# A change to a kernel

A Trainium2 kernel in raw Bass. Each change is traced through the code before it is run; then its result is given, and at the end why.

## The inputs

From the reference program:

~~~python
D_MODEL = 1024
BATCH = 1
SEQ = 2048
DEPTH = 1
DEC_BATCH = 8
DEC_SEQ = 1
PAST_LEN = 2048
PAGE_SIZE = 128
HEAD_DIM_A = 64
N_HEADS_A = D_MODEL // 128
N_KV_A = N_HEADS_A // 4
GROUP_A = N_HEADS_A // N_KV_A
WIDTH_A = N_HEADS_A * HEAD_DIM_A
WINDOW = 128
BLOCK_Q = 128
ROT_DIM = HEAD_DIM_A // 4
ROPE_THETA = 500000.0
HEAD_DIM_B = 128
N_HEADS_B = D_MODEL // 256
WIDTH_B = N_HEADS_B * HEAD_DIM_B
CHUNK_B = 64
EPS = 1e-6
PROJ_SIZES = [WIDTH_A, N_KV_A * HEAD_DIM_A, N_KV_A * HEAD_DIM_A, WIDTH_A,
              WIDTH_B, WIDTH_B, WIDTH_B, WIDTH_B]
D_IN = sum(PROJ_SIZES)
SPLIT_POINTS = [int(s) for s in np.cumsum(PROJ_SIZES)[:-1]]
kernel_name = 'hybrid_swa_sink_hgrn2_gated_merge_adaln_step'
_drawn_inputs = setup_inputs
def setup_inputs(seed: int = 0) -> dict:
    key = jax.random.key(seed)
    ks = jax.random.split(key, 24)
    f32 = jnp.float32
    nrm = lambda k, shape, s: jax.random.normal(k, shape, f32) * s
    D = D_MODEL
    return {
        'x_prompt': nrm(ks[0], (BATCH, SEQ, D), 1.0),
        'x_sample': nrm(ks[1], (DEC_BATCH, DEC_SEQ, D), 1.0),
        'cache_win_k': nrm(ks[2], (DEPTH, DEC_BATCH, WINDOW, N_KV_A, HEAD_DIM_A), 1.0),
        'cache_win_v': nrm(ks[3], (DEPTH, DEC_BATCH, WINDOW, N_KV_A, HEAD_DIM_A), 1.0),
        'state_hgrn': nrm(ks[4], (DEPTH, DEC_BATCH, N_HEADS_B, HEAD_DIM_B, HEAD_DIM_B), 0.3),
        'c_prompt': nrm(ks[5], (BATCH, D), 1.0),
        'c_sample': nrm(ks[6], (DEC_BATCH, D), 1.0),
        'w_ada': nrm(ks[7], (DEPTH, D, 3 * D), 0.5 * D ** -0.5),
        'b_ada': nrm(ks[8], (DEPTH, 3 * D), 0.02),
        'norm_g': 1.0 + nrm(ks[9], (DEPTH, D), 0.05),
        'w_in': nrm(ks[10], (DEPTH, D, D_IN), D ** -0.5),
        'q_norm_g': 1.0 + nrm(ks[11], (DEPTH, HEAD_DIM_A), 0.05),
        'k_norm_g': 1.0 + nrm(ks[12], (DEPTH, HEAD_DIM_A), 0.05),
        'sinks': nrm(ks[13], (DEPTH, N_HEADS_A), 0.5),
        'lb_logits': nrm(ks[14], (DEPTH + 1, WIDTH_B), 0.5),
        'o_norm_g': 1.0 + nrm(ks[15], (DEPTH, HEAD_DIM_B), 0.05),
        'w_merge': nrm(ks[16], (DEPTH, D, 2 * D), D ** -0.5),
        'b_merge': nrm(ks[17], (DEPTH, 2 * D), 0.1),
        'w_proj_a': nrm(ks[18], (DEPTH, WIDTH_A, D), WIDTH_A ** -0.5),
        'w_proj_b': nrm(ks[19], (DEPTH, WIDTH_B, D), WIDTH_B ** -0.5),
        'w_out': nrm(ks[20], (DEPTH, D, D), D ** -0.5),
    }
def setup_inputs(seed=0):
    import zlib
    import numpy as np
    out = dict(_drawn_inputs(seed))
    spreads = {}
    factors = {'q_norm_g': 27.185, 'sinks': 200.0, 'o_norm_g': 5.297, 'b_merge': 6.126}
    for name, (base, spread) in spreads.items():
        noise = np.random.default_rng([zlib.crc32(name.encode()), seed]).standard_normal(out[name].shape)
        drawn = base * np.exp(spread * noise) if base else spread * noise
        out[name] = __import__('jax').numpy.asarray(drawn.astype(out[name].dtype))
    for name, factor in factors.items():
        out[name] = (out[name] * factor).astype(out[name].dtype)
    return out
~~~

## The kernel

This version passes the check below. Parts that the changes do not touch are left out, as marked.

~~~python
import numpy as np
import concourse.bass as bass
from concourse import mybir
from contextlib import ExitStack
F32, F32R, I32, U8 = mybir.dt.float32, mybir.dt.float32r, mybir.dt.int32, mybir.dt.uint8
ALU, ACT, AX = mybir.AluOpType, mybir.ActivationFunctionType, mybir.AxisListType
D, SEQ, NS = 1024, 2048, 8
TB, NIT = 512, 4
P, KT, NT = 128, D // 128, TB // 128
HB = 4
DH, G, M4 = 64, 2, 4
EPS = 1e-6
NEG = -1e30
C_QA, C_KA, C_VA, C_ZA, C_QB, C_FB, C_IB, C_ZB = 0, 512, 640, 768, 1280, 1792, 2304, 2816
V_ADA, V_NG, V_BM, V_LB0, V_LB1, V_OG, NV = 0, 24, 32, 48, 52, 56, 57
def _merges():
    out = [(c, j) for j in range(4) for c in ("ga", "gb")]
    for j in range(8):
        out += [("pa", j), ("pb", j)] + ([("ga", j + 2), ("gb", j + 2)] if 1 < j < 6 else [])
    return out
UNITS = ([("B", t) for t in range(NT)] + [("A", t) for t in range(NT)] + [("za", m) for m in range(4)]
         + [("f", h) for h in range(4)] + [("qb", h) for h in range(4)] + [("ib", t) for t in range(NT)] + [("zb", h) for h in range(4)]
         + _merges()
         + [(o, t) for o in ("o0", "o1") for t in range(NT)])
NU = len(UNITS)
UIX = {u: n for n, u in enumerate(UNITS)}
OUT_COLS = {"o0": (0, 4), "o1": (4, 4)}
BLOCKS = ([("q", 3), ("k", 0), ("v", 0)] + [("q", m) for m in range(3)] + [("za", m) for m in range(4)]
# ... lines 29 to 31 left out
NB = len(BLOCKS)
BIX = {u: n for n, u in enumerate(BLOCKS)}
NSLOT, NRAW = 6, 3
SLOT = [n % NSLOT for n in range(22)] + [4, 5, 2, 3]
SLOT[18:22] = [0, 1, 2, 3]
SLOT += [n % NSLOT for n in range(24)] + list(range(8))
def unit_blocks(u):
    kind, j = UNITS[u]
    if kind == "A":
        return [BIX[("q", m)] for m in range(3)]
    if kind == "B":
        return [BIX[("q", 3)], BIX[("k", 0)], BIX[("v", 0)]]
    if kind == "ib":
        return [BIX[("ib", h)] for h in range(4)]
    if kind in OUT_COLS:
        c, n = OUT_COLS[kind]
        return [BIX[("out", c + i)] for i in range(n)]
    return [BIX[("pa" if kind == "pb" else kind, j)]]
FIRST_UNIT, FINAL_UNIT = {}, {}
for _u in range(NU):
    for _b in unit_blocks(_u):
        FIRST_UNIT.setdefault(_b, _u)
        FINAL_UNIT[_b] = _u
GROUPS = {0: [["q3", "k0", "v0"], ["q0", "q1", "q2"], ["za0", "za1", "za2", "za3"], ["f0", "f1", "f2", "f3"],
              ["qb0", "qb1", "qb2", "qb3"], ["ib0", "ib1", "ib2", "ib3"], ["zb0", "zb1", "zb2", "zb3"],
              ["ga0", "gb0", "ga1", "gb1"], ["ga2", "gb2", "ga3", "gb3"], ["ga4", "gb4", "ga5", "gb5"],
              ["ga6", "gb6", "ga7", "gb7"]],
          1: [["pa0", "pa1"], ["pa2", "pa3"], ["pa4", "pa5"], ["pa6", "pa7"],
              ["out0", "out1", "out2", "out3"], ["out4", "out5", "out6", "out7"]]}
GROUPS = {it: [[BIX[(n[:-1], int(n[-1]))] for n in g] for g in gs] for it, gs in GROUPS.items()}
EARLY = {BIX[n]: v for n, v in {("q", 3): .5, ("k", 0): .5, ("v", 0): 1, ("q", 0): 2, ("q", 1): 2.5,
                                ("q", 2): 3}.items()}
OUT_AT = (56.5, 57.5, 58, 59.5, 60.5, 61, 61.5, 62.5)
SPOT, HOLDER, ATTACH, BURST_AT = [], [], {}, {}
COST = {"A": 3, "B": 3, "pa": 2, "pb": 2}
BEGIN = [0]
for _u in range(NIT * NU):
    BEGIN.append(BEGIN[-1] + COST.get(UNITS[_u % NU][0], 4))
IDEAL, _due = [0] * (NIT * NB), []
for _n in reversed(range(NIT * NB)):
    _t = BEGIN[NU * (_n // NB) + FIRST_UNIT[_n % NB]] - 7
    _due.append(min([_t] + [_t_ - 2.75 for _t_ in _due[-1:]]))
    IDEAL[_n] = max([_u for _u in range(NIT * NU) if BEGIN[_u + 1] <= _due[-1]] + [0])
_holder, _prev = {}, -1
for _n in range(NIT * NB):
    _it, _b = divmod(_n, NB)
    kind, j = BLOCKS[_b]
    if SLOT[_b] >= NSLOT:
        _holder[SLOT[_b]] = _it * NU + UIX[("pa", 7)]
    _spot = max([SPOT[-1] if SPOT else -1, _n - NRAW if _n < 8 else -1, _holder.get(SLOT[_b], -1),
                 int(IDEAL[_n]) if _n >= 8 else -1])
    if _n - NRAW in BURST_AT and _n >= 8:
        _spot = max(_spot, int(BURST_AT[_n - NRAW] + .5))
    assert _spot < _it * NU + FIRST_UNIT[_b], (_n, _spot)
    SPOT.append(_spot)
    HOLDER.append(_holder.get(SLOT[_b], -1))
    ATTACH.setdefault(_spot, []).append(_n)
    _holder[SLOT[_b]] = _it * NU + FINAL_UNIT[_b]
    if (_n, _b) in [(_n, b) for g in GROUPS.get(_it, []) for b in g]:
        _prev = max(_prev + .5, _spot + 1, NU + 29.5 if _it else 0)
        if _n in EARLY:
            _prev = EARLY[_n]
        if kind == "out":
            _prev = NU + OUT_AT[j]
        BURST_AT[_n] = _prev
        assert kind in ("q", "k", "v", "out") or _prev < _it * NU + FIRST_UNIT[_b] + (1 if _n in EARLY else 0), (_n, _prev)
SIDE, USES, BANK, PARTS = {}, {b: [] for b in ("XA", "XB", "XC", "XD")}, {}, {}
def put(it, u, hf, task, a, bank=None, key=None):
    SIDE.setdefault((it, u, hf), []).append((task, a, bank, key or (it, task, a)))
for _t in range(NT):
    BANK[(-1, "xT", _t)] = "XB" if _t % 2 else "XA"
    USES[BANK[(-1, "xT", _t)]].append((-1, "xT", _t))
SAMPLE_SLOT = {}
S_AT, PV_AT = (19, 22, 25, 27, 30, 32, 35, 37), (24, 29, 34, 39)
BAND = 160
def at_half(it, n, *rest):
    put(it, n // 2, n % 2, *rest)
put(0, 0, 0, "xturn", 2)
put(0, 0, 1, "xturn", 3)
for it in range(NIT):
    if it == 0:
        put(0, 3, 0, "gm", 0, "XA")
        put(0, 4, 1, "late", 0)
        put(0, 8, 0, "gb", 0, "XB")
        put(0, 8, 1, "gS", 0, "XC")
        put(0, 30, 0, "srow", 0)
    if it < 2:
        for _n, _g in enumerate(GROUPS[it]):
            for _b in _g:
                _s = BURST_AT[it * NB + _b] - it * NU
                put(it, int(_s), int(2 * _s) % 2, "bu", _b, "XD", (it, "sg", _n))
            SAMPLE_SLOT[(it, _n)] = _s
    put(it, 2 if it else 20, 0, "at0", 0)
    for _t in range(NT):
        put(it, 2 + _t, 0, "qtB", _t, "XB" if _t % 2 else "XA")
        put(it, 6 + _t, 0, "qtA", _t, "XB" if _t % 2 else "XA")
    put(it, 3, 1, "rsk", 0)
    put(it, 5, 1, "kt", 0, "XA")
    put(it, 7, 1, "rsq", 0)
    for _n in range(8):
        at_half(it, S_AT[_n], "S", _n, "XA")
        at_half(it, S_AT[_n] + 1, "norm", _n)
    for _t in range(NT):
        at_half(it, PV_AT[_t], "PVa", _t, "XA")
        at_half(it, PV_AT[_t], "PV", _t, "XB")
    if it == 0:
        put(0, 20, 0, "dg", 3, "XA", (0, "dg", 0))
    else:
        for _h in range(HB):
            put(it, 17 + _h, 0, "dg", _h, "XC", (it, "dg", 0))
    for _l in range(7):
        at_half(it, 42 + 2 * _l, "level", _l, "XA" if _l % 2 else "XB")
    for _t in range(NT):
        put(it, 28 + _t, 0, "KT", _t, "XC")
        put(it, 28 + _t, 1, "o", _t, "XB")
# ... lines 147 to 151 left out
        for _n, _t in enumerate((2, 3, 0, 1)):
# ... lines 153 to 159 left out
        for _n in range(11):
# ... lines 161 to 167 left out
    if it == 1:
        for _b in range(NS):
            put(1, _b + 1, 0, "vB", _b, "XD")
            put(1, _b + 2, 0, "so", _b, "XC", (1, "so", 0))
        put(1, 10, 1, "srms", 0)
        put(1, 11, 1, "soss", 0, "XC")
        for _n in range(6):
# ... lines 175 to 179 left out
for it in range(NIT):
    for u in range(NU):
        for hf in (0, 1):
            for _task, _a, _bank, _key in SIDE.get((it, u, hf), []):
                if _bank:
                    if _key not in BANK:
                        BANK[_key] = _bank
                        USES[_bank].append(_key)
                    PARTS.setdefault(_key, []).append((_task, _a))
USE = {key: n for b in USES for n, key in enumerate(USES[b])}
AFTER_SCORES = {UIX[("f", 0)]: (UIX[("f", 0)], 1), UIX[("f", 1)]: (UIX[("f", 1)], 1), UIX[("f", 3)]: (UIX[("f", 3)] + 1, 0)}
SUMMED = {a: n + 1 for n, a in enumerate((2, 3, 6, 7, 8, 9, 10))}
TH = {(c, j): j for c in ("za", "f", "zb") for j in range(4)}
TH.update({(c, j): (4, 6, 0, 2, 0, 2, 0, 2)[j] + (c == "gb") for j in range(8) for c in ("ga", "gb")})
TH_PREV, _last = {}, {}
for _it in range(NIT):
    for _u in UNITS:
        if _u in TH:
            if TH[_u] in _last:
                TH_PREV[(_it,) + _u] = _last[TH[_u]]
            _last[TH[_u]] = (_it,) + _u
SEMS = (["D0_full", "D1_full", "D0_free", "D1_free"] + [f"X{c}_{w}" for c in "ABCD" for w in ("full", "free")]
        + [f"w_in{n}" for n in range(NRAW)] + ["w_hi", "w_lo", "burst", "th_full", "kk", "sq", "ssq", "qa", "k_sc",
           "lvl", "dgp", "at0", "smax", "p_exp", "p_norm", "kst", "on", "yf", "yh", "yl", "y7f", "y7h", "y7l", "x_in0", "x_in1", "xst", "rstd",
           "xn", "h_hi", "h_lo", "grow", "s_rows", "s_th", "s_sq8", "s_sc", "s_exp", "s_p", "ckv", "s_oT",
# ... lines 205 to 209 left out
def h_tiles(it, t):
    return 8 + 4 * it + t + 1 if it >= 0 else 2 * t + 2
class Eng:
    def __init__(self, eng, own, sems):
        self.e, self.own, self.sems = eng, own, sems
        self.n, self.seen, self.at = {}, {}, None
    def wait_ge(self, name, n):
        if n > self.seen.get(name, 0):
            self.e.wait_ge(self.sems[name], n)
            self.seen[name] = n
    def done(self, ins, name=None, at=None, by=1):
        name = name or self.own
        self.n[name] = self.n.get(name, 0) + by
        ins.then_inc(self.sems[name], by)
        self.at = (name, at or self.n[name])
    def settle(self):
        self.wait_ge(*self.at)
    def unit_full(self, it, u):
        self.wait_ge(f"D{u % 2}_full", (it * NU + u) // 2 + 1)
    def unit_left(self, it, kind, j):
        u = UIX[(kind, j)]
        self.wait_ge(f"D{u % 2}_free", (it * NU + u) // 2 + 1)
    def leave(self, ins, it, u):
        self.done(ins, f"D{u % 2}_free", (it * NU + u) // 2 + 1)
    def full(self, *key):
        self.wait_ge(f"{BANK[key]}_full", USE[key] + 1)
    def freed(self, *key):
        self.wait_ge(f"{BANK[key]}_free", USE[key] + 1)
    def free(self, ins, *key):
        self.done(ins, f"{BANK[key]}_free", USE[key] + 1)
def build(nc, A, O):
    ctx = ExitStack()
    with ctx:
        def sb(name, shape, dt=F32):
            return ctx.enter_context(nc.sbuf_tensor(name, shape, dt))
# ... lines 245 to 265 left out
        w_raw = sb("w_raw", [P, NRAW, KT, P])
        s_st, wide_w = [], []
        for n in ("hi", "lo"):
            first = ExitStack()
            first.enter_context(nc.sbuf_tensor(f"six_{n}", [P, NSLOT * KT * P], F32))
            half = first.enter_context(nc.sbuf_tensor(f"s_st_{n}", [P, NS // 2, HB * P], F32))
# ... lines 272 to 279 left out
        AT = R1[:, :].rearrange("p (h n) -> p h n", h=HB)
# ... lines 281 to 284 left out
        PT = R23[:, M4 * BAND:3 * M4 * BAND].rearrange("p (g m k) -> p g m k", g=G, m=M4)
# ... lines 286 to 291 left out
        kst = sb("kst_t", [P, HB, P])
        hS, yS = sb("hS_or_yS", [P, KT, 32]), sb("cT_or_ab", [P, KT, 32])
        srow = sb("srow", [P, TB])
        first = ExitStack()
        rowsS = first.enter_context(nc.sbuf_tensor("rowsS", [8, 1280], F32))
        first.close()
        rowsR = sb("rows_r", [104, 1280], F32R)
        qkS, vS, ibS = rowsS[:, 0:640], rowsS[:, 640:768], rowsS[:, 768:1280]
# ... lines 300 to 306 left out
        vrow, selbc = kst[0:NV, 0], kst[:, 1]
        first = ExitStack()
        sza = first.enter_context(nc.sbuf_tensor("silu_za", [P, 4, TB], F32))
        ibtok = first.enter_context(nc.sbuf_tensor("ibtok", [P, NT, HB * P], F32))
        vr = ibtok[:, 0:3, :].rearrange("p j (t c) -> p j t c", c=P)
        first.close()
        first = ExitStack()
        xr = first.enter_context(nc.sbuf_tensor("xr", [P, NT, D], F32))
        first.close()
        yb_hi, yb_lo = sb("yb_hi_t", [P, 4, TB], F32R), sb("yb_lo_t", [P, 4, TB], F32R)
        first = ExitStack()
        qq = first.enter_context(nc.sbuf_tensor("qq", [P, HB, TB], F32))
        ff = first.enter_context(nc.sbuf_tensor("ff", [P, HB, TB], F32))
        kk = first.enter_context(nc.sbuf_tensor("kk", [P, HB, TB], F32))
        qT = first.enter_context(nc.sbuf_tensor("qT_or_szb", [P, M4, TB], F32))
        first.close()
        szb = qT
        y_hi, y_lo = sb("y_hi_t", [P, KT, TB], F32R), sb("y_lo_t", [P, KT, TB], F32R)
        def thx(kind, j):
            n = TH[(kind, j)]
            return th[:, n, :] if n < 4 else (R2, R3)[n // 2 - 2][:, TB * (n % 2):TB * (n % 2) + TB]
        def f32(ap):
            return ap.bitcast(F32)
        esel = sb("esel", [P, NS], F32R)
        sm = sb("sm", [P, 688])
        def small(n, start=[0]):
            a = sm[:, start[0]:start[0] + n]
            start[0] += n
            return a
# ... lines 336 to 344 left out
        def part(n, start=[0]):
            a = sS[:, start[0]:start[0] + n]
            start[0] += n
            return a
# ... lines 349 to 357 left out
        for b, w in (("D0", 512), ("D1", 512), ("XA", 1024), ("XB", 1024), ("XC", 512), ("XD", 512)):
            pb[b] = ctx.enter_context(nc.psum_tensor(f"ps_{b}", [P, w], F32))
        XA, XB, XC, XD = (pb[b] for b in ("XA", "XB", "XC", "XD"))
        S = {n: ctx.enter_context(nc.semaphore("s_" + n)) for n in SEMS}
        def flat(t, n):
            return t.rearrange("p h n -> p (h n)")[:, 0:n]
# ... lines 364 to 367 left out
        mod_rows = ada[0]
        cT = yS
        xs_row = R3[0:8, :]
        bg = R1[:, D:2 * D]
        lm_in = acc[:, 0:80]
        w_in, w_merge = A["w_in"][0], A["w_merge"][0]
        w_pa, w_pb, w_out = A["w_proj_a"][0], A["w_proj_b"][0], A["w_out"][0]
        x, xs = A["x_prompt"][0], A["x_sample"][:, 0, :]
        def block_dmas(n):
            kind, j = BLOCKS[n % NB]
            dst = w_raw[:, n % NRAW]
            if kind in ("q", "za"):
                c = (C_QA if kind == "q" else C_ZA) + DH * j
                return [(dst[:, :, DH * g:DH * g + DH],
                         w_in[:, c + 256 * g:c + 256 * g + DH].rearrange("(k p) c -> p k c", p=P))
                        for g in range(G)]
            if kind == "pa":
                cs = slice(P * j, P * j + P)
                return [(dst[DH * g:DH * g + DH, 0:4, :],
                         w_pa[256 * g:256 * g + 256, cs].rearrange("(m p) c -> p m c", p=DH))
                        for g in range(G)] + [(dst[:, 4:8, :],
                                               w_pb[:, cs].rearrange("(h p) c -> p h c", p=P))]
            base = {"f": C_FB, "qb": C_QB, "k": C_KA, "v": C_VA, "ib": C_IB, "zb": C_ZB}
            src, c0 = ((w_in, base[kind] + P * j) if kind in base else
                       (w_out, P * j) if kind == "out" else (w_merge, P * j + (D if kind == "gb" else 0)))
            return [(dst, src[:, c0:c0 + P].rearrange("(k p) c -> p k c", p=P))]
        came, _c = [], [0] * NRAW
        for n in range(NIT * NB):
            _c[n % NRAW] += 16 * len(block_dmas(n))
            came.append(_c[n % NRAW])
        bursts = {}
        for it in (0, 1):
            for g in GROUPS[it]:
                for b in g[:-1]:
                    bursts[it * NB + b] = ("burst", sum(w[0] == "burst" for w in bursts.values()) + 1)
                bursts[it * NB + g[-1]] = ("XD_full", USE[(it, "sg", GROUPS[it].index(g))] + 1)
        blk = ctx.enter_context(nc.Block())
        @blk.sync
        def _(sp):
            s = Eng(sp, "none", S)
            def load(dst, src, name, **kw):
                s.done(sp.dma_start(dst, src, **kw), name, by=16)
            load(ident[:, :], A["c_ident"], "p_load0")
            load(misc[:, :], A["c_misc"], "p_load0")
            load(R2[0:8, :], A["c_sample"], "p_load0")
            load(R2[8:9, :], A["c_prompt"], "p_load0")
            def ada_load(k, h):
                load(ada[k].rearrange("p (s h n) -> p s h n", s=2, h=2)[:, :, h],
                     A["w_ada"][0, P * k:P * k + P, 0:2 * D].rearrange("p (s h n) -> p s h n", s=2, h=2)[:, :, h], f"ada{KT * h + k}")
            for t in range(NT):
                load(x_p[t], x[P * t:P * t + P, :], ("x_in0", "x_in1", "p_x2", "p_x3")[t])
            load(xs_row, xs, "p_load1")
            for r0, r1, n in ((V_ADA, V_NG, "b_ada"), (V_NG, V_BM, "norm_g"), (V_BM, V_LB0, "b_merge"),
                              (V_LB0, V_OG, "lb_logits")):
                load(vrow[r0:r1], A[n].rearrange("a (r c) -> (a r) c", c=P), "p_load1")
            load(vrow[V_OG:NV], A["o_norm_g"], "p_load1")
            for k in range(KT):
                ada_load(k, 0)
            def weights(n):
                if n >= NRAW:
                    s.wait_ge("w_lo", n - NRAW + 1)
                    if n - NRAW in bursts:
                        s.wait_ge(*bursts[n - NRAW])
                for dst, src in block_dmas(n):
                    load(dst, src, f"w_in{n % NRAW}")
            def x_tile(it, t):
                load(x_t[:, t % 2], x[(it + 1) * TB + P * t:(it + 1) * TB + P * t + P, :], f"x_in{t % 2}")
# ... lines 435 to 562 left out
        def _(pe):
            mm, tr = nc.tensor.matmul, nc.tensor.transpose
            s = Eng(pe, "none", S)
            s.wait_ge("p_load0", 64)
# ... lines 567 to 570 left out
            def ada_half(h):
                for p in range(4):
                    for k in (2 * p, 2 * p + 1):
                        s.wait_ge(f"ada{KT * h + k}", 16)
                    for n, b in (((0, "D0"), (2, "XC")), ((1, "D1"), (3, "XD")))[h]:
                        for k in (2 * p, 2 * p + 1):
                            r = slice(32 * (k % 4), 32 * (k % 4) + 32)
                            ins = mm(pb[b][r, :], cT[:, k, :], ada[k][:, 512 * n:512 * n + 512], start=k < 4, stop=k >= 4)
                    s.done(ins, "p_mod")
            def turn_rows(h):
                bank, c = ((pb["D0"], 0), (XC, P))[h]
                for i in range(8):
                    n = 4 * h + i % 4 + 8 * (i // 4)
                    ins = mm(bank[:, c + 9 * i:c + 9 * i + 9], mod_rows[:, P * n:P * n + P], sel, start=True, stop=True)
                s.done(ins, "p_T")
            s.wait_ge("p_load1", 16 * 6)
            s.done(tr(XD[:, 0:NV], vrow, ident[0:NV, 0:NV]), "p_T")
            ada_half(0)
            def x_turn(it, t, src):
                key = (it, "xT", t)
                bank = pb[BANK[key]]
                s.wait_ge(f"{BANK[key]}_free", USE[key])
                s.wait_ge("xn", 4 * (it + 1) + t + 1)
                for k in range(KT):
                    ins = tr(bank[:, P * k:P * k + P], src[:, P * k:P * k + P], ident[:, :])
                s.done(ins, f"{BANK[key]}_full")
# ... lines 597 to 606 left out
            def dense(it, u, hf_):
                kind, j = UNITS[u]
                blocks = unit_blocks(u)
                bank = pb[f"D{u % 2}"]
                s0, nb = SLOT[blocks[0]], len(blocks)
                if hf_ == 0:
                    s.wait_ge(f"D{u % 2}_free", (it * NU + u) // 2)
                    s.wait_ge("w_lo", it * NB + blocks[-1] + 1)
                    if it and u < NT:
                        s.wait_ge("h_lo", h_tiles(it - 1, u))
                    if (kind, j) == ("pa", 0):
                        s.wait_ge("yl", 16 * it + 4)
                    if (kind, j) == ("pb", 0):
                        s.wait_ge("yl", 16 * it + 8)
                hi, lo, k0, nk = h_hi, h_lo, 0, KT
                if kind == "pa":
                    hi, lo, nk = ya_hi, ya_lo, 4
                elif kind == "pb":
                    hi, lo, k0, nk = yb_hi, yb_lo, 4, 4
                elif kind in OUT_COLS:
                    hi, lo = y_hi, y_lo
                if it == 0 and u < NT:
                    s.wait_ge("h_lo", (1, 3, 2, 4, 5, 6, 7, 8)[2 * u + hf_])
                for k in range(hf_ * nk // 2, (hf_ + 1) * nk // 2):
# ... lines 631 to 634 left out
                    for r, (w, a) in enumerate(((w_hi, hi), (w_hi, lo), (w_lo, hi))):
                        go, end = (k == 0 and r == 0), (k == nk - 1 and r == 2)
                        if kind in ("A", "B", "ib", *OUT_COLS):
                            ins = mm(bank[:, 0:P * nb].rearrange("p (n c) -> p n c", c=P), a[:, k, P * j:P * j + P],
                                     w[:, s0:s0 + nb, k, :], start=go, stop=end)
                        else:
                            ins = mm(bank[:, :], w[:, s0, k0 + k, :], a[:, k, :], start=go, stop=end)
                if hf_:
                    s.done(ins, f"D{u % 2}_full")
            def side(it, task, a, key):
# ... lines 645 to 647 left out
                if task == "xturn":
                    x_turn(-1, a, x_p[a])
                    return
                if key not in USE:
                    return
                b = BANK[key]
                bank = pb[b]
                if PARTS[key][0] == (task, a):
                    s.wait_ge(f"{b}_free", USE[key])
                if task == "PVa":
                    return
                if task == "gm":
                    for p in range(4):
                        s.wait_ge(f"gw{p}", 16)
                        for n in range(2):
                            for k in (2 * p, 2 * p + 1):
                                r = slice(32 * (k % 4), 32 * (k % 4) + 32)
                                ins = mm(bank[r, 512 * n:512 * n + 512], cT[:, k, :],
                                         gate_w[p][:, k % 2, 512 * n:512 * n + 512], start=k < 4, stop=k >= 4)
                elif task == "gb":
                    s.wait_ge("grow", 1)
                    s.wait_ge("p_late", 1)
                    for n in range(2):
                        ins = mm(bank[:, 512 * n:512 * n + 512], selbc, grow[:, 512 * n:512 * n + 512],
                                 start=True, stop=True)
                elif task == "gS":
                    for k in range(KT):
                        ins = mm(bank[:, NS * k:NS * k + NS], grow[:, P * k:P * k + P], sel[:, 0:NS],
                                 start=True, stop=True)
                elif task == "bu":
                    n = it * NB + a
                    s.wait_ge("p_scale", 1)
                    s.wait_ge(f"w_in{n % NRAW}", came[n])
                    c = [b_ for _, b_ in PARTS[key]].index(a)
                    raw = w_raw[:, n % NRAW]
                    kind = BLOCKS[a][0]
                    if kind == "pa":
                        s.wait_ge("s_yb", 1)
                        s.freed(0, "sO", 1)
                        for h in range(2):
                            for k in range(4):
                                ins = mm(bank[32 * k:32 * k + 32, P * (2 * c + h):P * (2 * c + h) + P],
                                         yS[:, 4 * h + k, :], raw[:, 4 * h + k, :], start=True, stop=True)
                    else:
                        if kind == "out":
                            s.wait_ge("s_y", 4)
                        for k in range(KT):
                            ins = mm(bank[32 * (k % 4):32 * (k % 4) + 32, P * c:P * c + P], hS[:, k, :], raw[:, k, :],
                                     start=k < 4, stop=k >= 4)
                    if PARTS[key][-1] != (task, a):
                        s.done(ins, "burst")
                        return
                elif task in ("sx", "sy"):
                    s.freed(it, "sg", a)
                    nb = len(GROUPS[it][a]) * (2 if it and a < 4 else 1)
                    if task == "sy":
                        ins = mm(bank[0:8, 0:P * nb], sel[:, 0:NS], srow[:, 0:P * nb], start=True, stop=True)
                    else:
                        for c in range(nb):
                            ins = tr(bank[:, P * c:P * c + P], srow[:, P * c:P * c + P], ident[:, :])
                elif task == "sQ":
                    s.wait_ge("s_rows", 1)
                    for m in range(M4):
                        ins = tr(bank[:, NS * m:NS * m + NS], qkS[:, P * m:P * m + P], ident[0:NS, 0:NS])
                elif task == "sT":
                    s.wait_ge("ckv", 64 * (a + 1))
                    for b_ in range(4):
                        ins = tr(bank[:, P * b_:P * b_ + P], ckv[:, 0, b_, :], ident[:, :])
                elif task == "sS":
                    s.freed(0, "sQ", 0)
                    s.freed(0, "sT", a)
                    for b_ in range(4):
                        ins = mm(bank[0:8, P * b_:P * b_ + P], qz[:, 4 * a + b_], kTs[:, b_, :], start=True, stop=True)
                elif task == "sP":
                    s.wait_ge("s_p", a + 1)
                    for b_ in range(4):
                        ins = tr(bank[:, 8 * b_:8 * b_ + 8], ps_s[:, b_, :], ident[0:8, 0:8])
                elif task == "sO":
                    s.freed(0, "sP", a)
                    for b_ in range(4):
                        for g in range(G):
                            ins = mm(bank[DH * g:DH * g + DH, M4 * b_:M4 * b_ + M4], ckv[:, 1, b_, DH * g:DH * g + DH],
                                     pTs[:, 8 * b_ + M4 * g:8 * b_ + M4 * g + M4], start=True, stop=True)
                elif task == "vB":
                    s.wait_ge("s_ib", 1)
                    ins = mm(bank[:, :], esel[64:104, a:a + 1].broadcast_to([40, P]), ib2, start=True, stop=True)
                elif task == "so":
                    s.freed(1, "vB", a)
                    s.wait_ge("esel", 1)
                    for h in range(HB):
                        ins = mm(bank[32 * h:32 * h + 32, 0:P], qz_b[:, h, a, :], s_st[a][:, P * h:P * h + P],
                                 start=a == 0, stop=a == NS - 1)
                elif task == "soss":
# ... lines 741 to 746 left out
                elif task == "dg":
                    s.wait_ge("kk", 4 * it + 4)
                    s.unit_left(it, "qb", a)
                    for n in range(4 * a if it else 0, 4 * a + 4):
                        h, c = n // NT, P * (n % NT)
                        for g in range(4):
                            r = slice(c + 32 * g, c + 32 * g + 32)
                            ins = mm(bank[32 * g:32 * g + 32, 32 * n:32 * n + 32], kk[:, h, r], qq[:, h, r],
                                     start=True, stop=True)
                    if a < 3:
                        s.done(ins, "dgp")
                        return
                elif task == "level":
                    s.wait_ge("lvl", 8 * it + a + 1)
                    w = 2 ** a
                    for n in range(16):
                        h, c = n // NT, P * (n % NT)
                        for g in range(4) if a < 5 else (0, 2) if a == 5 else (0,):
# ... lines 765 to 767 left out
                            else:
                                left = m = w
                                right = qq[:, h, c + 32 * g + w:c + 32 * g + 2 * w]
                                row, col = 32 * g + w * (n % 2), n // 2
                            ins = mm(bank[row:row + left, m * col:m * col + m], kk[:, h, c + 32 * g:c + 32 * g + left],
                                     right, start=True, stop=True)
                elif task == "qtA":
                    s.wait_ge("qa", 8 * it + 4 + a + 1)
# ... lines 776 to 785 left out
                elif task == "S":
                    t, mp = divmod(a, 2)
                    s.freed(it, "kt", 0)
                    for m in range(2):
                        for g in range(G):
                            r = slice(DH * g, DH * g + DH)
                            for i in range(0, P, 32):
                                c = 512 * g + BAND * m
                                ins = mm(bank[i:i + 32, c:c + 160], qT[r, 2 * mp + m, P * t + i:P * t + i + 32],
                                         kT[r, P * t + i:P * t + i + 160], start=True, stop=True)
                elif task == "PV":
                    s.wait_ge("p_norm", 8 * it + 2 * a + 2)
                    s.wait_ge("vr", 96 * (it + 1))
                    for j in range(5):
                        for i in range(4):
                            r = slice(32 * i, 32 * i + 32)
                            val = vtok[r, a + j // 4] if j % 4 == 0 else vr[r, j - 1, a]
                            dst = (XA, XB)[i // 2][:, 512 * (i % 2):512 * (i % 2) + P].rearrange("p (m q) -> p m q", m=M4)
                            for g in range(G):
                                ins = mm(dst[DH * g:DH * g + DH], val[:, DH * g:DH * g + DH], PT[r, g, :, 32 * j:32 * j + 32],
                                         start=j == 0, stop=j == 4)
                            if (i, j) == (1, 4):
# ... lines 808 to 812 left out
                elif task == "o":
# ... lines 814 to 817 left out
                    for h in range(HB):
                        mm(bank[:, P * h:P * h + P], qq[:, h, P * a:P * a + P], state[:, h, :], start=True, stop=False)
                        ins = mm(bank[:, P * h:P * h + P], AT[:, h, P * a:P * a + P], ibtok[:, a, P * h:P * h + P],
                                 start=False, stop=True)
                elif task == "st":
                    s.freed(it, "KT", a)
                    for h in range(HB):
                        ins = mm(bank[:, P * h:P * h + P], kst[:, h, :], ibtok[:, a, P * h:P * h + P],
                                 start=True, stop=True)
                elif task == "yT":
                    s.wait_ge("on", 4 * it + a + 1)
                    for h in range(HB):
                        ins = tr(bank[:, P * h:P * h + P], kk[:, h, P * a:P * a + P], ident[:, :])
                if PARTS[key][-1] == (task, a):
                    s.done(ins, f"{b}_full")
            for it in range(NIT):
# ... lines 834 to 839 left out
        def _(act):
            fn = nc.scalar.activation
            s = Eng(act, "act_step", S)
            def split_hi(n):
                s.wait_ge(f"w_in{n % NRAW}", came[n])
                if HOLDER[n] >= 0:
                    s.unit_full(*divmod(HOLDER[n], NU))
                s.done(fn(w_hi[:, SLOT[n % NB]], w_raw[:, n % NRAW], ACT.Copy), "w_hi")
            def squares(src, t, junk):
                for c in range(2):
                    s.wait_ge("xst", s.n.get("xst", 0))
                    s.done(fn(junk, src[:, 512 * c:512 * c + 512], ACT.Square,
                              accum_out=xst[:, 2 * t + c:2 * t + c + 1]), "xst")
            def scale_x(it, t, src):
                s.wait_ge("rstd", it + 2)
                s.done(fn(src, src, ACT.Copy, scale=rst[:, t:t + 1]), "xn")
            def h_high(it, t):
                if it >= 0 and t == 0:
                    s.unit_full(it, UIX[("gb", 7)])
                s.freed(it, "xT", t)
                s.done(fn(h_hi[:, :, P * t:P * t + P], hf[t % 2], ACT.Copy), "h_hi")
            def h_high_half(t, q):
                s.freed(-1, "xT", t) if q else s.wait_ge("hm", t + 1)
                k = slice(4 * q, 4 * q + 4)
                s.done(fn(h_hi[:, k, P * t:P * t + P], hf[t % 2][:, k], ACT.Copy), "h_hi")
# ... lines 865 to 875 left out
            s.done(fn(lbt[:, 1:3, :], lbt[:, 1:3, :], ACT.Exp), "p_exp0")
            for n in ATTACH[-1]:
                split_hi(n)
            h_high_half(0, 0), h_high_half(1, 0)
# ... lines 880 to 884 left out
            def evac(it, u):
                kind, j = UNITS[u]
                bank = pb[f"D{u % 2}"]
                if kind in ("pa", "pb", *OUT_COLS):
                    return
                s.unit_full(it, u)
                if (kind, j) in TH:
                    dst = thx(kind, j)
                    if (it, kind, j) in TH_PREV:
                        it0, k0, j0 = TH_PREV[(it, kind, j)]
                        if k0 == "f":
                            s.wait_ge("kk", 4 * it0 + j0 + 1)
                        else:
                            s.unit_left(it0, {"ga": "pa", "gb": "pb"}.get(k0, k0), j0)
                    if kind == "za":
                        s.wait_ge("ssq", 8 * it + 8)
                    if (kind, j) == ("ga", 0):
                        s.freed(it, "PV", 3)
                if kind == "f":
                    s.leave(fn(dst, bank[:, :], ACT.Tanh, scale=0.5), it, u)
                elif kind in ("ga", "gb"):
                    c = 8 * (kind == "gb") + j
                    s.leave(fn(dst, bank[:, :], ACT.Tanh, scale=0.5, bias=bm_half[:, c:c + 1]), it, u)
                elif kind in ("za", "zb"):
                    s.done(fn(dst, bank[:, :], ACT.Tanh, scale=0.5), "th_full")
                elif kind == "qb":
                    s.leave(fn(qq[:, j, :], bank[:, :], ACT.Copy), it, u)
# ... lines 912 to 916 left out
                elif kind in ("A", "B"):
                    n = 8 * it + j + 4 * (kind == "A")
                    if it and n % 8 == 0:
                        s.unit_left(it - 1, "pb", 7)
                    s.wait_ge("ssq", n - 1)
                    w = 384 if kind == "A" else 256
                    ins = fn(sqt[:, j % 2, 0:w], bank[:, 0:w], ACT.Square)
                    if kind == "B":
                        ins = fn(vtok[:, 1 + j, :], bank[:, 256:384], ACT.Copy)
                    s.done(ins, "sq")
            def high(dst, n):
                s.done(fn(dst, yf[:, n % 2, :] if dst.shape[-1] == TB else
                          yf[:, n % 2, :].rearrange("p (m n) -> p m n", m=4), ACT.Copy), "yh", n + 1)
            def side(it, task, a, key):
                if key in USE:
                    bank = pb[BANK[key]]
                if task == "gm":
                    s.full(*key)
                    s.done(fn(grow, bank[:, :], ACT.Copy), "grow")
                    s.wait_ge("grow", 1)
                    s.free(fn(idle[:, :], idle[:, :], ACT.Copy), *key)
                elif task == "bu" and PARTS[key][-1] == (task, a):
                    g = key[2]
                    s.full(*key)
                    if g or it:
                        last = (it, g - 1) if g else (0, 10)
                        s.full(last[0], "sy" if last in ((0, 0), (0, 1), (0, 5)) else "sx", last[1])
                    n = P * len(PARTS[key]) * (2 if BLOCKS[a][0] == "pa" else 1)
                    s.free(fn(srow[:, 0:n], XD[:, 0:n], ACT.Copy), *key)
                elif task == "sx" and it == 0 and a != 4:
                    s.freed(*key)
                    src = red[:, SUMMED[a] % 2]
                    if a == 3:
                        s.done(fn(thS, src, ACT.Tanh, scale=0.5), "s_th")
                    elif a < 7:
                        s.done(fn(tS[:, 0:4] if a == 2 else tS[:, 4:8], src, ACT.Tanh, scale=0.5), "s_th")
                    else:
                        for c in range(4):
                            kind, j = BLOCKS[GROUPS[0][a][c]]
                            cb = 8 * (kind == "gb") + j
                            ins = fn(thg[:, 2 * j + (kind == "gb"), :], src[:, c, :], ACT.Tanh, scale=0.5,
                                     bias=bm_half[:, cb:cb + 1])
                        s.done(ins, "s_th")
                elif task == "sy" and a in (0, 1):
                    s.full(*key)
                    dst, w = (sq_in, 256) if a == 0 else (acc[0:8, 0:384], 384)
                    s.done(fn(dst, bank[0:8, 0:w], ACT.Square), "s_sq8")
                elif task == "sS":
                    s.wait_ge("s_sc", a + 1)
                    fn(ps_s, ps_s, ACT.Exp)
                    s.done(fn(ses, ses, ACT.Exp), "s_exp")
                elif task == "qtA":
# ... lines 969 to 1005 left out
            for it in range(NIT):
                for u in range(NU):
                    for hf_ in (0, 1):
                        if hf_:
                            evac(it, u)
                            if UNITS[u] == ("pb", 7):
# ... lines 1012 to 1014 left out
                                s.done(fn(y_hi[:, 7, P:TB], yf[:, 1, P:TB], ACT.Copy), "yh", 16 * it + 16)
                            for n in ATTACH.get(it * NU + u, []):
                                split_hi(n)
                        for task, a, _, key in SIDE.get((it, u, hf_), []):
                            side(it, task, a, key)
                            if task == "PV":
                                s.freed(it, "PV", a)
                                if it == 1 and a == 0:
                                    s.wait_ge("s_st_out", 16 * NS)
                                high(ya_hi[:, :, P * a:P * a + P], 16 * it + a)
                            if task == "PV" and a == 3:
                                s.done(fn(kT[:, 0:P], kT[:, TB:TB + P], ACT.Copy))
                                s.full(it, "PV", 3)
                                s.done(fn(vtok[:, 0, :], vtok[:, NT, :], ACT.Copy))
                            if task == "yT":
                                s.freed(it, "yT", a)
                                high(yb_hi[:, :, P * a:P * a + P], 16 * it + 4 + a)
                        if hf_ and UNITS[u][0] == "pb" and UNITS[u][1] < 7:
                            j = UNITS[u][1]
                            s.wait_ge("yf", 8 * it + j + 1)
                            high(y_hi[:, j, :], 16 * it + 8 + j)
        @blk.vector
        def _(dve):
# ... lines 1038 to 1040 left out
            def do(ins, name=None):
                s.done(ins, name)
                s.settle()
            def leave(ins, it, u):
                s.leave(ins, it, u)
                s.settle()
            def free(ins, *key):
                s.free(ins, *key)
                s.settle()
            def bear():
                v.memset(idle[:, :], 0.0)
            def rsqrt(out, a, t, u):
                do(ts(t.bitcast(I32), a.bitcast(I32), 1, None, ALU.logical_shift_right))
                do(ts(out.bitcast(I32), t.bitcast(I32), -1.0, float(0x5F3759DF), ALU.mult, ALU.add))
                for _ in range(3):
                    do(tt(t, out, out, ALU.mult))
                    do(tt(u, t, a, ALU.mult))
                    do(ts(t, u, -0.5, 1.5, ALU.mult, ALU.add))
                    do(tt(out, out, t, ALU.mult))
            def rotate(q, row, n):
                x16 = q[:, :, 0:16].rearrange("p n (c d) -> p n c d", c=2)
                np_ = q.shape[0]
                r1, r2 = rt1[0:np_, 0:n], rt2[0:np_, 0:n]
                row = row[0:np_]
                s.done(tt(r1, x16, row[:, 0:8].unsqueeze(1).unsqueeze(1).broadcast_to([np_, n, 2, 8]), ALU.mult))
                for c in range(2):
                    s.done(tt(r2[:, :, c, :], x16[:, :, 1 - c, :],
                              row[:, 8 + 8 * c:16 + 8 * c].unsqueeze(1).broadcast_to([np_, n, 8]), ALU.mult))
                s.settle()
                return tt(x16, r1, r2, ALU.add)
            def wide(c0, n):
                return vec[:, c0:c0 + KT].unsqueeze(2).broadcast_to([P, KT, n])
            def row_scales(it):
                s.wait_ge("xst", 8 * (it + 2))
                do(tt(xw3, xst[:, 0:8:2], xst[:, 1:8:2], ALU.add))
                do(ts(xw3, xw3, 1.0 / D, EPS, ALU.mult, ALU.add))
                rsqrt(rst, xw3, xw1, xw2)
                do(ts(rst, rst, 1.0, None, ALU.mult), "rstd")
            def modulate(it, t):
                s.full(it, "xT", t)
                s.wait_ge("h_lo", h_tiles(it, t - 2) if t >= 2 else h_tiles(it - 1, t + 2))
                bank = pb[BANK[(it, "xT", t)]]
                for k in range(KT):
                    ins = ts(hf[t % 2][:, k, :], bank[:, P * k:P * k + P], gscale[:, k, 8:9], shift[:, k, 8:9],
                             ALU.mult, ALU.add)
                free(ins, it, "xT", t)
            def modulate_half(t, q):
                s.full(-1, "xT", t)
                if t >= 2:
                    s.wait_ge("h_lo", t + 1)
                bank = pb[BANK[(-1, "xT", t)]]
                for k in range(4 * q, 4 * q + 4):
                    ins = ts(hf[t % 2][:, k, :], bank[:, P * k:P * k + P], gscale[:, k, 8:9], shift[:, k, 8:9],
                             ALU.mult, ALU.add)
                free(ins, -1, "xT", t) if q else do(ins, "hm")
            def modulation(h):
                s.wait_ge("p_T", 3 + h)
                k = slice(4 * h, 4 * h + 4)
                bank, c = ((pb["D0"], 0), (XC, P))[h]
                rows = [bank[:, c + 36 * n:c + 36 * n + 36].rearrange("p (k b) -> p k b", b=9) for n in (0, 1)]
                b_sh, b_sc, g_n = (vec[:, c0 + 4 * h:c0 + 4 * h + 4].unsqueeze(2).broadcast_to([P, 4, 9])
                                   for c0 in (V_ADA, V_ADA + KT, V_NG))
                s.done(tt(shift[:, k, :], rows[0], b_sh, ALU.add))
                do(tt(gscale[:, k, :], rows[1], b_sc, ALU.add))
                do(stt(gscale[:, k, :], gscale[:, k, :], 1.0, g_n, ALU.add, ALU.mult))
# ... lines 1106 to 1162 left out
            def evac(it, u):
# ... lines 1164 to 1224 left out
                elif kind in OUT_COLS:
# ... lines 1226 to 1229 left out
                    do(tt(xr[:, j, c0:c0 + w], xr[:, j, c0:c0 + w], acc[:, 0:w], ALU.add), "s_o" if kind == "o1" else "s_o1" if it == NIT - 1 else None)
            def column_sums(it, a, key, dst=None):
                s.full(*key)
                if dst is None:
                    n = SUMMED[a]
                    if n > 2:
                        s.wait_ge("s_th", n - 2)
                    dst = red[:, n % 2]
                if it and a == 0:
                    s.wait_ge("s_th", SUMMED[10])
                ins = v.tensor_reduce(dst, bank_of(key)[:, 0:TB].rearrange("p (c g b) -> p c b g", g=4, b=32)[:, :, 0:NS, :],
                                      AX.X, ALU.add)
                free(ins, *key)
            def bank_of(key):
                return pb[BANK[key]]
            def blocks(a, w):
                r = a[:, :, 0:TB].rearrange("p h (n c r) -> p h n c r", c=2, r=w)
                return r[:, :, :, 0, :], r[:, :, :, 1, :]
            def yf_slot(n):
                s.wait_ge("yl", n - 1)
                return yf[:, n % 2, :].rearrange("p (m n) -> p m n", m=4)
# ... lines 1251 to 1512 left out
        def _(pool):
            g_ = nc.gpsimd
            s = Eng(pool, "pool_step", S)
            def split_lo(n):
                s.wait_ge("w_hi", n + 1)
                c = SLOT[n % NB]
                for k in range(0, KT, 2):
                    ins = g_.tensor_tensor(w_lo[:, c, k:k + 2], w_raw[:, n % NRAW, k:k + 2], f32(w_hi[:, c, k:k + 2]),
                                           ALU.subtract)
                s.done(ins, "w_lo")
            def h_low(it, t):
                s.wait_ge("h_hi", h_tiles(it, t))
                c = slice(P * t, P * t + P)
                for k in range(0, KT, 2):
                    ins = g_.tensor_tensor(h_lo[:, k:k + 2, c], hf[t % 2][:, k:k + 2], f32(h_hi[:, k:k + 2, c]), ALU.subtract)
                s.done(ins, "h_lo")
            def low(dst, hi, n):
                s.wait_ge("yh", n + 1)
                src = yf[:, n % 2, :]
                if dst.shape[-1] != TB:
                    src = src.rearrange("p (m n) -> p m n", m=4)
                s.done(g_.tensor_tensor(dst, src, f32(hi), ALU.subtract), "yl", n + 1)
# ... lines 1535 to 1592 left out
    key = np.arange(BAND)
# ... lines 1594 to 1606 left out
OUTS = [(1, SEQ, D), (NS, 1, D), (1, 1, P, G, DH), (1, 1, P, G, DH), (1, 1, HB, P, P),
        (1, NS, P, G, DH), (1, NS, P, G, DH), (1, NS, HB, P, P)]
INS = ["x_prompt", "x_sample", "cache_win_k", "cache_win_v", "state_hgrn", "c_prompt", "c_sample", "w_ada",
       "b_ada", "norm_g", "w_in", "q_norm_g", "k_norm_g", "sinks", "lb_logits", "o_norm_g", "w_merge",
       "b_merge", "w_proj_a", "w_proj_b", "w_out"]
def kernel(**inputs):
    import concourse.bacc as bacc
    from concourse.bass_utils import run_bass_kernel_spmd
    nc = bacc.Bacc("TRN2", target_bir_lowering=False, num_devices=1, dynamic_dma_scratch_size=1024)
    arrays = {n: np.ascontiguousarray(inputs[n]) for n in INS}
    arrays.update(constants())
    aps = {n: nc.dram_tensor(f"in_{n}", a.shape, mybir.dt.from_np(a.dtype), kind="ExternalInput").ap()
           for n, a in arrays.items()}
    outs = [nc.dram_tensor(f"out_{n}_dram", s, F32, kind="ExternalOutput").ap() for n, s in enumerate(OUTS)]
    build(nc, aps, outs)
    r = run_bass_kernel_spmd(nc, [{f"in_{n}": a for n, a in arrays.items()}], core_ids=[0])
    return tuple(r.results[0][f"out_{n}_dram"] for n in range(len(OUTS)))
~~~

## The check

Each version is built for the chip and then run in the instruction-level simulator with its race detector on. The run must end, and the outputs must be finite and agree with the reference within bounds. A version can fail by a data race, a semaphore race, a deadlock, NaN or inf, wrong values, a read of memory that it has not written, or a refusal by the build. The simulator fills memory that was never written with NaN and refuses most reads of bytes that still belong to an earlier tile. The race detector takes semaphore waits and drains, with what follows from them, as order. Queue order serves between TensorE's matmuls and transposes, except in the row-tile case below; on another engine it does not order a compute instruction's write after an earlier compute instruction's read, whatever the distance. It also counts as data races, when nothing orders them, two engines on one PSUM bank and 32-partition quadrant, reads included; two matmuls from different row tiles of one tiling mode into one bank and quadrant; and two Pool instructions in which different Q7 cores both read or both write the same 16 partitions, the cores being counted from each operand's start partition. A wait on an engine's compute instruction covers its earlier compute instructions. Most reads of SBUF or PSUM bytes last written under another tensor's name are refused, padding included.

## Change 1, to the kernel above

~~~diff
--- before.py
+++ after.py
@@ -62,7 +62,7 @@
 EARLY = {BIX[n]: v for n, v in {("q", 3): .5, ("k", 0): .5, ("v", 0): 1, ("q", 0): 2, ("q", 1): 2.5,
                                 ("q", 2): 3}.items()}
 OUT_AT = (56.5, 57.5, 58, 59.5, 60.5, 61, 61.5, 62.5)
-SPOT, HOLDER, ATTACH, BURST_AT = [], [], {}, {}
+SPOT, HOLDER, ATTACH, BURST_AT, PAIR = [], [], {}, {}, {}
 COST = {"A": 3, "B": 3, "pa": 2, "pb": 2}
 BEGIN = [0]
 for _u in range(NIT * NU):
@@ -94,6 +94,9 @@
         if kind == "out":
             _prev = NU + OUT_AT[j]
         BURST_AT[_n] = _prev
+        _g = [g for g in GROUPS[_it] if _b in g][0]
+        if _g.index(_b) % 2 and _b - 1 in _g:
+            PAIR[_n], BURST_AT[_n - 1] = _n - 1, _prev
         assert kind in ("q", "k", "v", "out") or _prev < _it * NU + FIRST_UNIT[_b] + (1 if _n in EARLY else 0), (_n, _prev)
 SIDE, USES, BANK, PARTS = {}, {b: [] for b in ("XA", "XB", "XC", "XD")}, {}, {}
 def put(it, u, hf, task, a, bank=None, key=None):
@@ -119,6 +122,8 @@
         for _n, _g in enumerate(GROUPS[it]):
             for _b in _g:
                 _s = BURST_AT[it * NB + _b] - it * NU
+                if it * NB + _b in PAIR.values():
+                    continue
                 put(it, int(_s), int(2 * _s) % 2, "bu", _b, "XD", (it, "sg", _n))
             SAMPLE_SLOT[(it, _n)] = _s
     put(it, 2 if it else 20, 0, "at0", 0)
@@ -395,12 +400,17 @@
         for n in range(NIT * NB):
             _c[n % NRAW] += 16 * len(block_dmas(n))
             came.append(_c[n % NRAW])
-        bursts = {}
+        bursts, bursts_so_far = {}, 0
         for it in (0, 1):
             for g in GROUPS[it]:
-                for b in g[:-1]:
-                    bursts[it * NB + b] = ("burst", sum(w[0] == "burst" for w in bursts.values()) + 1)
-                bursts[it * NB + g[-1]] = ("XD_full", USE[(it, "sg", GROUPS[it].index(g))] + 1)
+                for b in g:
+                    n = it * NB + b
+                    lead = n + 1 if n in PAIR.values() else n
+                    if lead == it * NB + g[-1]:
+                        bursts[n] = ("XD_full", USE[(it, "sg", GROUPS[it].index(g))] + 1)
+                    else:
+                        bursts[n] = bursts[n - 1] if n in PAIR else ("burst", bursts_so_far + 1)
+                        bursts_so_far = bursts[n][1]
         blk = ctx.enter_context(nc.Block())
         @blk.sync
         def _(sp):
@@ -678,22 +688,26 @@
                     n = it * NB + a
                     s.wait_ge("p_scale", 1)
                     s.wait_ge(f"w_in{n % NRAW}", came[n])
-                    c = [b_ for _, b_ in PARTS[key]].index(a)
-                    raw = w_raw[:, n % NRAW]
+                    c = GROUPS[it][key[2]].index(a)
+                    raw, two = w_raw[:, n % NRAW:n % NRAW + 1], 1
+                    if n in PAIR:
+                        s.wait_ge(f"w_in{(n - 1) % NRAW}", came[n - 1])
+                        first, c, two = (n - 1) % NRAW, c - 1, 2
+                        raw = w_raw[:, first:first + 2] if first < 2 else w_raw[:, 2::-2]
                     kind = BLOCKS[a][0]
                     if kind == "pa":
                         s.wait_ge("s_yb", 1)
                         s.freed(0, "sO", 1)
                         for h in range(2):
                             for k in range(4):
-                                ins = mm(bank[32 * k:32 * k + 32, P * (2 * c + h):P * (2 * c + h) + P],
-                                         yS[:, 4 * h + k, :], raw[:, 4 * h + k, :], start=True, stop=True)
+                                dst = bank[32 * k:32 * k + 32, P * 2 * c:P * 2 * (c + two)].rearrange("p (n h c) -> p n h c", n=two, h=2)
+                                ins = mm(dst[:, :, h], yS[:, 4 * h + k, :], raw[:, :, 4 * h + k, :], start=True, stop=True)
                     else:
                         if kind == "out":
                             s.wait_ge("s_y", 4)
                         for k in range(KT):
-                            ins = mm(bank[32 * (k % 4):32 * (k % 4) + 32, P * c:P * c + P], hS[:, k, :], raw[:, k, :],
-                                     start=k < 4, stop=k >= 4)
+                            dst = bank[32 * (k % 4):32 * (k % 4) + 32, P * c:P * (c + two)].rearrange("p (n c) -> p n c", c=P)
+                            ins = mm(dst, hS[:, k, :], raw[:, :, k, :], start=k < 4, stop=k >= 4)
                     if PARTS[key][-1] != (task, a):
                         s.done(ins, "burst")
                         return
@@ -941,7 +955,7 @@
                     if g or it:
                         last = (it, g - 1) if g else (0, 10)
                         s.full(last[0], "sy" if last in ((0, 0), (0, 1), (0, 5)) else "sx", last[1])
-                    n = P * len(PARTS[key]) * (2 if BLOCKS[a][0] == "pa" else 1)
+                    n = P * len(GROUPS[it][g]) * (2 if BLOCKS[a][0] == "pa" else 1)
                     s.free(fn(srow[:, 0:n], XD[:, 0:n], ACT.Copy), *key)
                 elif task == "sx" and it == 0 and a != 4:
                     s.freed(*key)
~~~

### Trace

1. Hunks, in order.
 - `PAIR` dict added.
 - Schedule loop: a burst block at an odd place in its group, directly after its partner in `BLOCKS`, records `PAIR[_n] = _n - 1`, and the partner's `BURST_AT` moves to the second's time.
 - `put` of "bu": lead blocks are skipped, so `PARTS` holds fewer entries.
 - `bursts`: rebuilt, one target value per pair (semaphores `burst`, `XD_full`).
 - PE "bu": column from `GROUPS`, a wait on both `w_in` semaphores, a two-block moving operand from `w_raw`, 256 columns of XD (512 for paired "pa").
 - ACT "bu": copied length from `GROUPS[it][g]`.

2. Which blocks pair? The `BLOCKS` tail is left out; the printed head gives q3,k0,v0 = 0,1,2, q0..q2 = 3,4,5 and za = 6..9. `SLOT` has 22+4+24+8 = 58 entries, which fits f 10-13, qb 14-17, ib 18-21, zb 22-25, merges 26-49, out 50-57. The pairs are then (0,1), (3,4), (6,7), (8,9), and so on. With the `_merges()` order, pa0,pa1 = 34,35 and pa6,pa7 = 48,49 pair, while pa2,pa3 = 36,39 stay single because `_b - 1 in _g` fails. The code handles both, and a different hidden order would change only which blocks pair.

3. Semaphore arithmetic. Group [0,1,2]: n=0 has lead 1, not last, so ("burst",1); n=1 copies it; n=2 is `("XD_full", ...)`. Group [3,4,5]: 3 and 4 get ("burst",2). Group [6..9]: 6 and 7 get ("burst",3); 8 has lead 9, the last, so XD_full, and so does 9. For single 36 the value is so_far+1, and for 39 XD_full. On PE, `if PARTS[key][-1] != (task, a): s.done(ins, "burst")` now runs once per pair that is not last: once for each of these three groups, none for [34,35], once for [36,39]. The counts agree.

4. Raw slot reuse. Can a load overwrite a slot before the pair has read it? Load n+2 reuses the slot of n-1 and waits `bursts[n-1]`, the pair's own increment; load n+3 waits `bursts[n]`, the same. No uncovered read remains. Can the pair wait on itself? Pair (n-1,n) needs load n, which waits `bursts[n-3]`. In (8,9), load 9 waits `bursts[6]`, the pair before. Load 4 waits `bursts[1]`, issued at .5, while pair (3,4) runs at 2.5. No block of a pair is three before its partner.

5. PE against ACT order: do later bursts stall a split that PE needs? The loop reads the moved `BURST_AT[_n - NRAW]` for n+2 after iteration n has changed it. First trips: blocks 6 and 7 have spots of at least 3 and 4, and their pair stands near 5. Spot 9 is then at least 5, while `IDEAL[9]` is 8 (due 29, BEGIN[9]=28). Pair (8,9) at 9 gives spot 11 at least 9, with IDEAL 10. In general `IDEAL` spaces due times by 2.75, so two blocks are at least 5.5 apart, more than one unit's cost of 4; the new bound of spot[n]+1 for n+2 is met.

6. Where holders push spots: 24 and 25 use slots 2 and 3, held until unit 23. Spot 24 is about 23, 25 about 24, and the pair's burst about 25. Block 27 then needs spot at least 25, below its first unit 29. Blocks 18-21 have spots 15,15,16,17 and bursts 16, 16.5, 17, 18; moving 18 to 16.5 asks spot 21 to be at least 17, which it is. The asserts hold here.

7. Last trips, "out" in iteration 1, relative to NU: pair times are 57.5, 59.5, 61, 62.5. Spot 53 is at least int(58)=58, before first unit 60. Spot 55 is at least 60, spots 56 and 57 at least 60 and 61, before unit 64. Blocks 117 and 118 get at least 63, before unit 68. Load 55 waits the group's XD_full at 59.5; pair (54,55) at 61 follows. Load 57 waits that pair, and its own pair is at 62.5. ACT at unit 60 returns early from `evac` for out units, so split 55 does not wait on unit 60. No cycle appears. The remaining sync-queue order is left out and cannot be judged.

8. Operand shapes. `raw[:, :, k, :]` is [128,2,128] with steps 1024 and 1, and `dst` is [32,2,128]: 256 fp32 columns inside XD's one 2 KiB bank. The stationary `hS[:, k, :]` is [128,32]. For "pa", `dst[:, :, h]` has step 256: with two=2, h=0 writes columns 0-127 and 256-383, h=1 the others; raw entry n lands at 256n+128h, as before. With a single 39, c=1 gives columns 256-511.

9. Slot wrap. When n-1 is 2 mod 3 (8,9), the raw slots are 2 and 0; `w_raw[:, 2::-2]` by Python indexing yields 2 then 0, step -2048 elements. That fits a signed 16-bit step. Whether the builder's slice accepts a negative step is not shown; the Trainium skill reports a backward row step read correctly on VectorE only, not on TensorE. This stays the open risk.

10. Accumulation. Do two blocks in one start clear each other? The Trainium skill's PSUM page says a first matmul clears bits over the bank in the quadrants written and a later one adds where the bit is set. Here k=0..3 start one quadrant each over 256 columns, then k=4..7 add to the same 256. The next pair's start clears bits only after the first sum is complete, and data stay. All these burst matmuls contract over 128 partitions, so no different row tiles arise among them.

11. Missing columns or lengths? ACT copies `P * len(GROUPS[it][g])`: 384 for the 3-block groups, 512 for four blocks, 2·2·128 = 512 for "pa". All those columns are written: k0's pair covers 0-255, v0 (c=2) 256-383. `PARTS[key][0]` is now the pair's second member, where PE waits `XD_free`; `PARTS[key][-1]` is unchanged, because a group's last block is never a lead. `SAMPLE_SLOT` still takes the last block's time, as `_s` is set before `continue`.

12. Names: `first` and `two` are local to `side`, with no printed read of an outer `first` there. Waits moved: the lead's `w_in` wait is kept as `came[n - 1]`. `p_scale`, `s_yb` and `s_y` waits remain before the matmuls.

13. Weighing: no race, cycle or wrong column is found in the printed lines. The riskiest new access is the two-slot read of `w_raw`, closed by the two `w_in` waits and the shared `bursts` value. What remains is the negative-step slice at build and the hidden sync loop. The forecast is a pass.

Verdict before the run: it passes the check (chance of passing: 77 in 100).

### Result

The version passed the check. It also gave the right result on a Trainium2 chip.

## Why change 1 passed

A near version failed with a data race:

~~~text
RaceCondition: Single-core race (core 0)
READ(w_raw) without proper synchronization with prior op WRITE(w_raw) that updates s_w_in0 to 832, but this READ only waited on s_w_in0 >= 816. The prior op is SDMA packets on HWDGE queue of SP (qSPDynamicHW) engines 0,1,2,3,4,5,6,7,8,9,10,11,12,13,14,15 (#241 on engine 0).
Prior Instruction I-451 :  SP DMACopy wait:S[s_w_lo]>=97 out=[dt.float32@w_raw_set:[[3072, 128], [128, 8], [1, 128]]] in=[dt.float32@in_w_merge_set+1664:[[2048, 128], [262144, 8], [1, 128]]] queue=qSPDynamicHW mode=Copy oob_is_err=True cce_op=AluOpType.bypass single_packet=False ant_dge_precooked=True  update:S[s_w_in0]+=16
[cut]
~~~

From that version to this one:

~~~diff
--- before.py
+++ after.py
@@ -96,5 +96,5 @@
         BURST_AT[_n] = _prev
         _g = [g for g in GROUPS[_it] if _b in g][0]
-        if _g.index(_b) % 2:
+        if _g.index(_b) % 2 and _b - 1 in _g:
             PAIR[_n], BURST_AT[_n - 1] = _n - 1, _prev
         assert kind in ("q", "k", "v", "out") or _prev < _it * NU + FIRST_UNIT[_b] + (1 if _n in EARLY else 0), (_n, _prev)
~~~

The easiest break was pairing two blocks that stand together in a group but not in `BLOCKS`. `GROUPS[1]` has ["pa2", "pa3"]. With merges in `_merges()` order these are blocks 36 and 39, so in iteration 1 n = 94 and 97. The guard `_g.index(_b) % 2 and _b - 1 in _g` refuses the pair, since 38 (gb4) is in no group of iteration 1.

The near version lacked `_b - 1 in _g`, so `PAIR[97] = 96`. PE, at pa3, then waited `came[96]` on `w_in0` and read slots 0 and 1. `came[96]` is 51 DMAs × 16 = 816, the value the message prints.

The overwriting load in the message waits `s_w_lo` ≥ 97, so it is n = 99, slot 0. Its source column 1664 = 1024 + 5·128 is gb5, block 41. In `weights`, it waits for a burst only `if n - NRAW in bursts`. Block 96 is not in `bursts`, which is filled from `GROUPS` alone, so nothing holds load 99 (to 832) behind that PE read. That is the race; the reader is likely the pa3 burst, as the cut message does not show it.

In the passing version every paired lead is itself a group member, so it gets a `bursts` entry: a load waits for the shared burst before reusing either slot.

The trace in hindsight. The forecast was right. Step 2 decided it by noting that 36 and 39 "stay single because `_b - 1 in _g` fails", and step 4 showed that the loads which reuse a pair's slots wait on its burst; neither said what pairing 39 with 38 would have done. Step 5 is false in saying "the new bound of spot[n]+1 for n+2": for the pair (18,19), step 6's own burst of 16.5 gives a bound of 17, while spot 19 plus one is 16. Spot 21 is 17, so the schedule stands. The pass settles step 9's doubt: the builder takes `w_raw[:, 2::-2]`, and the chip run was right too. Step 2 rested on the left-out tail of `BLOCKS`, which the message's n = 99 as gb5 supports; step 7 left the sync order open.

To carry over. When two buffered loads are merged into one read, check that partners are adjacent in load order, not merely in their group, and that each has an entry that the reloading queue waits on before reusing its slot.
